# A change to a kernel

A Trainium2 kernel in raw Bass. Each change is traced through the code before it is run; then its result is given, and at the end why.

## The inputs

From the reference program:

~~~python
D_MODEL = 1024
BATCH = 1
SEQ = 128
DEPTH = 1
DEC_BATCH = 1
DEC_SEQ = 512
PAST_LEN = 256
GRID_W = 64
N_HEADS = 8
HEAD_DIM = 64
V_HEAD_DIM = 2 * HEAD_DIM
Q_WIDTH = N_HEADS * 2 * HEAD_DIM
ATTN_WIDTH = N_HEADS * V_HEAD_DIM
ROPE_AXIS_DIM = HEAD_DIM // 2
ROPE_BASE = 10000.0
Q_BLOCK = 128
CHUNK = 128
GMLP_WIDTH = D_MODEL
N_GMLP_GROUPS = 8
GMLP_GROUP_DIM = GMLP_WIDTH // N_GMLP_GROUPS
N_EXPERTS = 16
EC_CAPACITY_FACTOR = 2
D_EXPERT = 2048
IN_WIDTH = 2 * Q_WIDTH + ATTN_WIDTH + 2 * GMLP_WIDTH + 2 * D_MODEL
EPS = 1e-6
kernel_name = "hybrid_diffattn_gmlp_ecmoe_prefix_step"
_drawn_inputs = setup_inputs
def setup_inputs(seed: int = 0) -> dict:
    key = jax.random.key(seed)
    ks = jax.random.split(key, 32)
    f32 = jnp.float32
    nrm = lambda k, shape, s: jax.random.normal(k, shape, f32) * s
    D = D_MODEL
    return {
        'x_prompt': nrm(ks[0], (BATCH, SEQ, D), 1.0),
        'x_sample': nrm(ks[1], (DEC_BATCH, DEC_SEQ, D), 1.0),
        'cache_k': nrm(ks[2], (DEC_BATCH, DEPTH, PAST_LEN, N_HEADS, 2, HEAD_DIM), 1.0),
        'cache_v': nrm(ks[3], (DEC_BATCH, DEPTH, PAST_LEN, N_HEADS, V_HEAD_DIM), 1.0),
        'c': nrm(ks[4], (DEC_BATCH, D), 1.0),
        'c_ctx': nrm(ks[5], (D,), 1.0),
        'w_ada': nrm(ks[6], (DEPTH, D, 6 * D), D ** -0.5),
        'b_ada': nrm(ks[7], (DEPTH, 6 * D), 0.02),
        'norm1_g': 1.0 + nrm(ks[8], (DEPTH, D), 0.02),
        'norm2_g': 1.0 + nrm(ks[9], (DEPTH, D), 0.02),
        'w_in': nrm(ks[10], (DEPTH, D, IN_WIDTH), D ** -0.5),
        'q_norm_g': 1.0 + nrm(ks[11], (DEPTH, HEAD_DIM), 0.02),
        'k_norm_g': 1.0 + nrm(ks[12], (DEPTH, HEAD_DIM), 0.02),
        'lambda_q1': nrm(ks[13], (DEPTH, HEAD_DIM), 0.1),
        'lambda_k1': nrm(ks[14], (DEPTH, HEAD_DIM), 0.1),
        'lambda_q2': nrm(ks[15], (DEPTH, HEAD_DIM), 0.1),
        'lambda_k2': nrm(ks[16], (DEPTH, HEAD_DIM), 0.1),
        'subln_g': 1.0 + nrm(ks[17], (DEPTH, V_HEAD_DIM), 0.02),
        'gmlp_ln_g': 1.0 + nrm(ks[18], (DEPTH, GMLP_WIDTH), 0.02),
        'gmlp_ln_b': nrm(ks[19], (DEPTH, GMLP_WIDTH), 0.02),
        'w_spatial': nrm(ks[20], (DEPTH, N_GMLP_GROUPS, CHUNK, CHUNK), CHUNK ** -0.5),
        'b_spatial': 1.0 + nrm(ks[21], (DEPTH, N_GMLP_GROUPS, CHUNK), 0.02),
        'w_out': nrm(ks[22], (DEPTH, D, D), D ** -0.5),
        'w_router': nrm(ks[23], (DEPTH, D, N_EXPERTS), D ** -0.5),
        'w_gate_e': nrm(ks[24], (DEPTH, N_EXPERTS, D, D_EXPERT), D ** -0.5),
        'w_up_e': nrm(ks[25], (DEPTH, N_EXPERTS, D, D_EXPERT), D ** -0.5),
        'w_down_e': nrm(ks[26], (DEPTH, N_EXPERTS, D_EXPERT, D), D_EXPERT ** -0.5),
    }
def setup_inputs(seed=0):
    import zlib
    import numpy as np
    out = dict(_drawn_inputs(seed))
    spreads = {}
    factors = {'norm1_g': 3.367,
     'norm2_g': 2.952,
     'q_norm_g': 8.0,
     'k_norm_g': 3.112,
     'lambda_q1': 4.781,
     'lambda_k1': 5.044,
     'lambda_q2': 4.768,
     'lambda_k2': 4.994,
     'subln_g': 3.882,
     'gmlp_ln_g': 5.567,
     'gmlp_ln_b': 5.296,
     'b_spatial': 4.607}
    for name, (base, spread) in spreads.items():
        noise = np.random.default_rng([zlib.crc32(name.encode()), seed]).standard_normal(out[name].shape)
        drawn = base * np.exp(spread * noise) if base else spread * noise
        out[name] = __import__('jax').numpy.asarray(drawn.astype(out[name].dtype))
    for name, factor in factors.items():
        out[name] = (out[name] * factor).astype(out[name].dtype)
    return out
~~~

## The kernel

This version passes the check below. Parts that the changes do not touch are left out, as marked.

~~~python
from contextlib import ExitStack
import numpy as np
import concourse.bass as bass
from concourse import mybir
F32 = mybir.dt.float32
F32R = mybir.dt.float32r
U32 = mybir.dt.uint32
ALU = mybir.AluOpType
ACT = mybir.ActivationFunctionType
AX = mybir.AxisListType
P = 128
D = 1024
KT = D // P
LAT = 512
CTX = 128
NL = LAT // P
NT = NL + CTX // P
# ... lines 18 to 23 left out
G = 8
E = 16
FE = 2048
CAP_L = 2 * LAT // E
# ... lines 28 to 32 left out
CW = 512
CK = 4
# ... lines 35 to 60 left out
    before = [m for m in range(n) if RAW_SLOT[m] == RAW_SLOT[n]]
# ... lines 62 to 74 left out
    before = [m for m in SPLIT[:SPLIT_AT[n]] if split_slot(m) == split_slot(n)]
# ... lines 76 to 87 left out
NROWS = 40 + 6 * KT
# ... lines 89 to 117 left out
def unit_groups(u):
    h, t = u // NT, u % NT
    own = groups_a(u - 2) if u >= 2 else []
# ... lines 121 to 143 left out
STRIP = 32
COLS_X = CAP_L + STRIP
PARTS_X = COLS_X // STRIP
QUARTER = D // 4
# ... lines 148 to 153 stand in the diff
PLACE = {t: p for p, t in enumerate(ORDER)}
def second_halves():
    first = ORDER[0]
    steps = [("C", 0), ("N", first, 0), ("W", first, 1), ("X", first, 0), ("X", ORDER[1], 0), ("N", first, 1), ("R", first)]
    for p in range(1, NL):
        t, before = ORDER[p], ORDER[p - 1]
        steps += [("X", before, 1), ("S", before), ("N", t, 0), ("W", t, 1), ("L", before), ("N", t, 1)]
        if p < NL - 1:
            steps += [("P", before), ("R", t), ("X", ORDER[p + 1], 0)]
# ... lines 163 to 177 stand in the diff
GROUP = [range(NL), range(NL, NT)]
# ... lines 179 to 187 stand in the diff
    before = [p for m, p in enumerate(P2[:n]) if bank2(m) == bank2(n)]
    return before[-1] if before else None
def emptier(p):
    return "act" if p[0] == "X" else "context" if p[0] == "W" and p[1] == NL else "dve"
# ... lines 192 to 194 left out
def constants():
    half = HD // 4
# ... lines 197 to 202 left out
    sin = np.zeros((TOK, HD), np.float32)
    cos[:LAT] = np.cos(ang)
    sin[:LAT] = np.sin(ang) * sign
    rope = np.stack([a.reshape(NT, P, HD).transpose(1, 0, 2) for a in (cos, sin)], axis=1)
    ident = np.eye(P, dtype=np.float32)
    hilo = np.zeros((P, 2), np.float32)
    for strip in range(4):
        hilo[32 * strip:32 * strip + 2] = np.eye(2, dtype=np.float32)
# ... lines 211 to 217 stand in the diff
        return nc.dram_tensor(name, shape, F32, kind="Internal").ap()
    q_d, k_d, v_d = (scratch(n, [TOK, D]) for n in ("q_scr", "k_scr", "v_scr"))
    xn_d = [scratch("xn_scr_l", [LAT, D]), scratch("xn_scr_c", [CTX, D])]
    gate_d = scratch("gate_scr", [2, 2, D])
    w_ada = A["w_ada"].rearrange("z k n -> (z k) n")
    w_in = A["w_in"].rearrange("z k n -> (z k) n")
    w_out = A["w_out"].rearrange("z k n -> (z k) n")
    w_gate = A["w_gate_e"].rearrange("z e (k p) n -> (z e) p k n", p=P)
# ... lines 226 to 249 left out
    def expert_buffer(i):
        return raw_slot(EXPERT_SLOT[i % NEX]).rearrange("p a n -> p (a n)")
# ... lines 252 to 254 left out
    def place(name, shape, dt=F32, offset=None):
        size = 4 * int(np.prod(shape[1:]))
        o = at[0] if offset is None else offset
        assert o + size <= end, (name, o + size - end)
        if offset is None:
            at[0] += (size + 31) // 32 * 32
        return nc.alloc_sbuf_tensor_at(name, list(shape), dt, offset=o)
# ... lines 262 to 269 left out
    ident = place("ident_sb", [P, P])
# ... lines 271 to 275 left out
    root = place("root", [P, 40])
    rstd = place("rstd", [P, 40])
    newton = place("newton", [P, 40])
# ... lines 279 to 285 stand in the diff
    wspT = place("wspT", [P, G, P])
    bstat = place("bstat", [P, NT, 2, 6])
    mv = place("mv", [P, NT, 2])
# ... lines 289 to 295 left out
    WORK = at[0]
# ... lines 297 to 302 left out
    rows = place("rows", [NROWS, P], offset=WORK + 4 * NT * D + 4096)
# ... lines 304 to 346 left out
    x2 = place("x2", [P, NT, D], offset=WORK)
# ... lines 348 to 358 left out
    older = place("older", [P, E])
# ... lines 360 to 362 left out
    gate_l = place("gate_l", [2 * E, 2 * CAP_L])
    idx_ul = place("idx_ul", [2 * E, CAP_L], U32)
    idx_fl = place("idx_fl", [2 * E, 2 * CAP_L])
    gate_r = place("gate_r", [2 * E, 2 * CAP_L])
    idx_rl = place("idx_rl", [2 * E, 2 * CAP_L])
    gate_x = place("gate_x", [E, CAP_C])
    gate_sx = place("gate_sx", [E, 4, STRIP])
    idx_ux = place("idx_ux", [E, CAP_C], U32)
# ... lines 371 to 376 stand in the diff
    amp_x = place("amp_x", [P, KT, COLS_X])
    shift_x = place("shift_x", [P, KT, COLS_X])
    gate2_l = place("gate2_l", [P, CW])
# ... lines 380 to 382 left out
    xm = place("xm", [P, KT, COLS_X])
    assert at[0] <= LOW
    at[0] = KEEP
    xe = place("xe", [P, KT, COLS_X])
    hT = place("hT", [P, 3, FE // P, STRIP])
    sg = place("sg", [P, 3, CW])
# ... lines 389 to 394 stand in the diff
    assert at[0] <= WORK - 512
    xg = place("xg", [P, PARTS_X, QUARTER], offset=WORK)
    xt = place("xt", [P, PARTS_X, KT, STRIP], offset=WORK + 4 * COLS_X * KT)
# ... lines 398 to 400 left out
    bank_all = nc.alloc_psum_tensor("banks", [P, 8, CW], F32)
    def bank(i):
        return bank_all[:, i, :]
    with ctx:
        def sem(name):
            return ctx.enter_context(nc.semaphore(name))
        def sems(names):
            return [sem(n) for n in names.split()]
        raw_in = [sem(f"raw_in{i}") for i in range(NRAWE + NOWN)]
        hi_done, lo_done, chunk_read = sems("hi_done lo_done chunk_read")
        dve_self, pool_self = sems("dve_self pool_self")
        rows_in, const_in, lam_in, wsp_in, ln_in, wr_in = sems("rows_in const_in lam_in wsp_in ln_in wr_in")
        x_load = [sem(f"x_load{t}") for t in range(NT)]
        rowsT_done, cols_ready, cond_ready, lam_sums, lam_exps = sems("rowsT_done cols_ready cond_ready lam_sums lam_exps")
        var_ready, log_ready, root_done = sems("var_ready log_ready root_done")
        ssum_ready, xn_ready, amp_ready, h_hi_ready, h_ready, k_hi, k_lo = sems("ssum_ready xn_ready amp_ready h_hi_ready h_ready k_hi k_lo")
        ada_done, m4_ready, conv_done, conv_ready = sems("ada_done m4_ready conv_done conv_ready")
        grow_out = [sem(f"grow_out{i}") for i in range(2)]
        piece_done, piece_out_act, piece_out_dve = sems("piece_done piece_out_act piece_out_dve")
        tab_ready, wspT_done, wspT_ready = sems("tab_ready wspT_done wspT_ready")
        sq_free, rstd_ready, swp_ready, qk_ready = sems("sq_free rstd_ready swp_ready qk_ready")
        qk_out = [sem(f"qk_out{i}") for i in range(2)]
        stage_out = [sem(f"stage_out{i}") for i in range(NSTAGE)]
        stage_mul, zn_pre, zn_ready = sems("stage_mul zn_pre zn_ready")
        qk_in, v_in = sem("qk_in"), [sem(f"v_in{i}") for i in range(2)]
        half_done, gate_out, gate_mul = sems("half_done gate_out gate_mul")
        tr_done, qk_hi = sems("tr_done qk_hi")
        tr_emptied = {"qk": sem("qk_lo"), "a": sem("aT_ready")}
        sc_done, max_done, exp_done = ([sem(f"{n}{i}") for i in range(2)] for n in ("sc_done", "max_done", "exp_done"))
        a_done, pv_done, o_ready, osq_ready, og_ready = sems("a_done pv_done o_ready osq_ready og_ready")
        merged, mhi_ready, gate1_in, x2_first, x2_ready, x2_sq, xn2_ready, x2_out = sems("merged mhi_ready gate1_in x2_first x2_ready x2_sq xn2_ready x2_out")
        xn_out = [sem(f"xn_out{i}") for i in range(2)]
        x2_in = [sem(f"x2_in{t}") for t in range(NT)]
        p2_done, p2_emptied, p2_out_act, p2_out_context, rstd2_ready, wrs_ready, ones_ready = sems("p2_done p2_emptied p2_out_act p2_out_context rstd2_ready wrs_ready ones_ready")
        p2_out = {"dve": p2_emptied, "act": p2_out_act, "context": p2_out_context}
# ... lines 436 to 442 stand in the diff
        block = ctx.enter_context(nc.Block(no_gpsimd_drain=True))
        def qk_parts(h, first, ps):
            p = h % 2
# ... lines 446 to 453 left out
        def wait_read(eng, n):
            b = n // 2
            kind, j = BLOCKS[b]
            if kind == "wo":
                eng.wait_ge(p2_done, P2.index(("W", ORDER[-1] if j else NT - 1, j)) + 1)
# ... lines 459 to 465 left out
        def wait_emptied(eng, step):
            who, count = emptied_piece2(P2.index(step))
            eng.wait_ge(p2_out[who], count)
        @block.sync
        def _(sp):
# ... lines 471 to 477 left out
            def load_expert(i):
                slot = EXPERT_SLOT[i]
                sp.dma_start(expert_buffer(i), expert_source(0, i)).then_inc(raw_in[slot], 16)
# ... lines 481 to 485 left out
            for i, name in enumerate(["lambda_q1", "lambda_k1", "lambda_q2", "lambda_k2"]):
                sp.dma_start(lamv[:, i, :], A[name].broadcast_to([P, HD])).then_inc(lam_in, 16)
            sp.dma_start(g_sub[:, :], A["subln_g"].broadcast_to([P, VD])).then_inc(lam_in, 16)
            for i, name in enumerate(["q_norm_g", "k_norm_g"]):
                sp.dma_start(tab[:, i, :, :, :].rearrange("p a t d -> p (a t d)"), A["rope"]).then_inc(lam_in, 16)
                sp.dma_start(gain[:, i, :], A[name].broadcast_to([P, HD])).then_inc(lam_in, 16)
            sp.dma_start(w_sp[:, :, :], A["w_spatial"].rearrange("z g p q -> p (z g) q")).then_inc(wsp_in, 16)
            sp.dma_start(w_r[:, :, :], A["w_router"].rearrange("z (k p) e -> p (z k) e", p=P)).then_inc(wr_in, 16)
# ... lines 494 to 527 left out
            for i in range(2):
                sp.dma_start(gate1[:, i, :], gate_d[i, 0:1, :].broadcast_to([P, D])).then_inc(gate1_in, 16)
            for t in range(NT):
                sp.wait_ge(merged, t + 1)
                sp.dma_start(x2[:, t, :], x_l[:, t, :] if t < NL else x_c[:, 0, :]).then_inc(x2_in[t], 16)
# ... lines 533 to 539 left out
            def store_tile(t):
                p = PLACE[t]
                sp.wait_ge(x2_ready, p + 1)
                sp.dma_start(y_l[:, t, :] if t < NL else y_c[:, 0, :], x2[:, t, :]).then_inc(x2_out if t < NL else x2c_out, 16)
                sp.wait_ge(xn2_ready, p + 1)
                sp.dma_start(xn_d[0][t * P:(t + 1) * P, :] if t < NL else xn_d[1], xn[p % 2][:, :]).then_inc(xn_out[p % 2], 16)
            for t in range(NL):
                store_tile(t)
            sp.wait_ge(p2_done, P2.index(("W", NL, 0)) + 1)
            for i in range(3, 7):
                load_expert(i)
            sp.wait_ge(p2_done, P2.index(("W", NL, 1)) + 1)
# ... lines 552 to 558 stand in the diff
                sp.dma_start(gate2_l[CAP_L * i:CAP_L * i + CAP_L, :], gate_d[0, 1:2, CW * i:CW * i + CW].broadcast_to([CAP_L, CW])).then_inc(gate2_in, 16)
            for i in range(4):
                c = slice(CW // 2 * i, CW // 2 * i + CW // 2)
                sp.dma_start(gate2_c[STRIP * i:STRIP * i + STRIP, :], gate_d[1, 1:2, c].broadcast_to([STRIP, CW // 2])).then_inc(gate2_in, 16)
            def expert_loads(e, last):
                for i in range(EC):
# ... lines 565 to 570 left out
                    sp.wait_ge(chunk_read, e * EC + (i + 1))
                    sp.dma_start(expert_buffer(j % EC), src).then_inc(raw_in[EXPERT_SLOT[j % NEX]], 16)
# ... lines 573 to 577 left out
        def _(act):
# ... lines 579 to 590 left out
            for i, name in enumerate(["c", "c_ctx", "norm1_g", "norm2_g"]):
                v = A[name]
                flat = v.rearrange("(k p) -> k p", p=P) if len(v.shape) == 1 else v.rearrange("z (k p) -> (z k) p", p=P)
                act.dma_start(rows[8 * i:8 * i + 8, :], flat).then_inc(rows_in, 16)
            act.dma_start(rows[32:40, :], A["b_spatial"].rearrange("z g p -> (z g) p")).then_inc(rows_in, 16)
            act.dma_start(rows[40:NROWS, :], A["b_ada"].rearrange("z (k p) -> (z k) p", p=P)).then_inc(rows_in, 16)
            act.dma_start(ident[:, :], A["ident"]).then_inc(rows_in, 16)
            def take_ada(a):
# ... lines 599 to 602 left out
                nc.scalar.activation(m4[:, i % 2, :], bank(ada_bank(a)), ACT.Copy).then_inc(m4_ready, 1)
# ... lines 604 to 618 left out
            def first_hi(k):
                n = 2 * FIRST_K
                act.wait_ge(raw_in[RAW_SLOT[n]], raw_count(n))
                nc.scalar.activation(w_hi[:, split_slot(n), k], raw_slot(RAW_SLOT[n])[:, k], ACT.Copy).then_inc(*((k_hi, 1) if k < CK - 1 else (hi_done, 1)))
# ... lines 623 to 626 left out
            act.dma_start(hilo[:, :], A["hilo"]).then_inc(const_in, 16)
            act.dma_start(pick[:, :, :].rearrange("p a b -> p (a b)"), A["pick"]).then_inc(const_in, 16)
            act.dma_start(b12[:, :], A["b_ada"].rearrange("z (a n) -> (z a) n", n=CW)).then_inc(const_in, 16)
            act.dma_start(quarter[:, :], A["quarter"]).then_inc(quarter_in, 16)
# ... lines 631 to 745 left out
            for u in range(NU):
                own, qk = unit_groups(u)
# ... lines 748 to 836 left out
        def _(dve):
# ... lines 838 to 971 left out
            nc.vector.tensor_reduce(lam[:, 0:2], lamv[:, :, :].rearrange("p (a b) d -> p a b d", b=2)[:, :, 0, :], axis=AX.X,
                                    op=ALU.add).then_inc(lam_sums, 1)
            spatial(0)
            for b in range(FIRST_K, FIRST_B):
# ... lines 976 to 1001 left out
                if (kind, j) == ("v", 1):
# ... lines 1003 to 1005 left out
                    nc.vector.tensor_scalar(var[:, 0:NT], mv[:, :, 1], EPS, None, ALU.add).then_inc(var_ready, 1)
# ... lines 1007 to 1030 left out
                if b == SPATIAL_AFTER:
                    for i in range(2 * NT):
# ... lines 1033 to 1037 left out
                        nc.vector.tensor_tensor(w, bank(n % RING).rearrange("p (g c) -> p g c", c=P), bias, ALU.add).then_inc(piece_out_dve, 1)
                    dve.wait_ge(piece_out_dve, emptied_before(PIECE_AT["sp", 2 * NT - 1] + 1, "dve"))
            link(amplitude(amp2, 3, 24, 0, KT))
            def combine(u):
# ... lines 1042 to 1048 left out
                nc.vector.scalar_tensor_tensor(out=p_0[:, p, 0:nk], in0=p_1[:, p, 0:nk], scalar=rin[:, 1:2], in1=p_0[:, p, 0:nk],
                                               op0=ALU.mult, op1=ALU.add).then_inc(a_done, 1)
            def gated(m):
# ... lines 1052 to 1057 left out
                nc.vector.scalar_tensor_tensor(out=w, in0=gate_s[:, t, :], scalar=1.0, in1=w, op0=ALU.add, op1=ALU.mult).then_inc(gate_mul, 1)
            def router_weights():
# ... lines 1060 to 1063 left out
                nc.vector.tensor_reduce(cpart[:, :, :], w_rc[:, :, :, :].rearrange("p c k e -> p c e k"), axis=AX.X, op=ALU.add).then_inc(wrs_ready, 1)
# ... lines 1065 to 1080 left out
            def heads_ask(first, last):
                c = slice(first * H, last * H)
                dve.wait_ge(osq_ready, NU - NT + last)
                nc.vector.tensor_scalar(var[:, c], var[:, c], 1.0 / VD, EPS, ALU.mult, ALU.add).then_inc(var_ready, 1)
# ... lines 1085 to 1088 left out
            for u in range(NU):
                own, qk = unit_groups(u)
# ... lines 1091 to 1117 left out
            def piece2(step):
                n = P2.index(step)
                dve.wait_ge(p2_done, n + 1)
                return bank(bank2(n))
            def output_half(t, half):
# ... lines 1123 to 1125 left out
                ps = piece2(("W", t, half))
                c = slice(half * CW, (half + 1) * CW)
                s = (t + half) % 2
                own = xw[:, s * CW:s * CW + CW]
# ... lines 1130 to 1154 stand in the diff
                    nc.vector.memset(gate_sx[:, :, :], 0.0)
                    link(nc.vector.memset(idx_sx[:, :, :], 0.0))
                    nc.vector.tensor_copy(cst[:, :, :].rearrange("p c e -> p (c e)"), piece2(("C", t, 0))[:, 0:2 * E]).then_inc(p2_emptied, 1)
                    wait_emptied(dve, ("C", t, 0))
# ... lines 1159 to 1172 left out
                elif what == "T":
                    for half in range(2):
# ... lines 1175 to 1177 left out
                        nc.vector.tensor_tensor(m_lo[:, t, c, :], ps.rearrange("p (k t) -> p k t", k=4), m_hi[:, t, c, :],
                                                ALU.subtract).then_inc(p2_emptied, 1)
                elif what == "W":
                    if t < NL:
                        output_half(t, half[0])
                elif what == "V":
                    output_half(NL, t)
# ... lines 1185 to 1192 stand in the diff
                    part = newton[:, 24 + t:25 + t]
                    if half[0] == 0:
                        link(nc.vector.tensor_scalar(part, newton[:, 8 + t:9 + t], 1.0 / D, EPS, ALU.mult, ALU.add))
                    else:
                        nc.vector.tensor_scalar(var[:, t:t + 1], newton[:, 16 + t:17 + t], 1.0 / D, part, ALU.mult, ALU.add).then_inc(var_ready, 1)
                elif what == "R":
                    finish_rsqrt(1, t, (rstd2_ready, PLACE[t] + 1))
                elif what == "L":
                    g = LG_PLACE[t]
                    nc.vector.scalar_tensor_tensor(out=lg[:, g, :], in0=piece2((what, t, 0))[:, 0:E], scalar=rstd[:, t:t + 1], in1=cst[:, int(t == NL), :],
                                                   op0=ALU.mult, op1=ALU.add).then_inc(p2_emptied, 1)
# ... lines 1204 to 1206 left out
                elif what == "U":
# ... lines 1208 to 1211 left out
                    nc.vector.tensor_tensor(lg[:, g, :], lg[:, g, :], rst[:, g, 3:4].broadcast_to([P, n, E]), ALU.mult).then_inc(aff_ready, 1)
                elif what == "A":
                    ps = piece2((what, t, 0))
                    if t == 0:
                        nc.vector.tensor_copy(affL[0][:, :], ps[0:2 * E, 0:LAT // 2]).then_inc(p2_emptied, 1)
                    else:
                        nc.vector.tensor_copy(affC[0][:, :], ps[0:E, 0:CTX]).then_inc(p2_emptied, 1)
                    wait_emptied(dve, (what, t, 0))
                elif what == "K":
# ... lines 1221 to 1229 left out
                    elif latent:
                        nc.vector.tensor_copy(gate_l[:, CAP_L:], gate_l[:, 0:CAP_L])
                        nc.vector.tensor_copy(twice(gate_r), again(gate_l[:, 0:CAP_L][:, ::-1])).then_inc(top_ready, 1)
# ... lines 1233 to 1235 left out
                    else:
# ... lines 1237 to 1241 left out
                        last.then_inc(idx_ready, 1)
                elif what == "J" and t == 0:
# ... lines 1244 to 1247 left out
                    nc.vector.tensor_scalar(others[:, :], chosen[:, :], -1.0, 1.0, ALU.mult, ALU.add)
                    nc.vector.tensor_tensor(gate_l2[:, :], gate_a, older[:, :], ALU.max).then_inc(p2_emptied, 1)
                    wait_emptied(dve, (what, t, 0))
                elif what == "J":
                    ps = piece2((what, t, 0))
                    idx_a, idx_b = ps[:, 0:E], ps[:, 3 * E:4 * E]
                    nc.vector.tensor_tensor(chosen[:, :], idx_a, chosen[:, :], ALU.mult)
# ... lines 1255 to 1260 stand in the diff
                    last.then_inc(p2_emptied, 1)
                elif what == "F":
                    ps = piece2(("F", 0, 0))
                    nc.vector.tensor_scalar(idx_g[2][:, :], ps[:, 0:E], 4.0, quarter[:, 0:1], ALU.mult, ALU.add).then_inc(idxg_ready, 1)
                    for i in range(4):
# ... lines 1266 to 1272 stand in the diff
            wait_emptied(dve, P2[-1])
            def col(a, x):
                return a[:, x:x + 1] if isinstance(x, int) else a[:, bass.ds(x, 1)]
            def gated_output(e, first, last):
                if last:
                    dve.wait_ge(context_done, 1)
                else:
                    dve.wait_ge(chunk_read, e * EC + EC)
# ... lines 1281 to 1291 left out
            def expert(e, first, last):
                for n, part in enumerate(PARTS):
                    if n < 2:
                        dve.wait_ge(up_done, e * 2 + (n + 1))
                    else:
                        dve.wait_ge(chunk_read, e * EC + ES)
                    dve.wait_ge(sg_ready, e * 3 + (n + 1))
                    in_turn = lambda a: a.rearrange("p (f j a) -> p f a j", j=STRIP, a=2)
                    nc.vector.tensor_tensor(hid[:, part, :].rearrange("p (f a j) -> p f a j", j=STRIP, a=2), in_turn(bank(3 + part)),
                                            in_turn(sg[:, part, :]), ALU.mult).then_inc(hid_ready, 1)
                    if n != 1:
                        dve.wait_ge(hid_ready, e * 3 + (n + 1))
                        parts = slice(2, 3) if part == 2 else slice(0, 2)
                        nc.vector.transpose(hT[:, parts, :, :].rearrange("p a f t -> p (a f t)"),
# ... lines 1306 to 1312 stand in the diff
                expert(e, False, False)
            expert(E - 1, False, True)
        @block.gpsimd
        def _(pool):
# ... lines 1317 to 1326 left out
            def swapped_part(i):
# ... lines 1328 to 1332 left out
                nc.gpsimd.tensor_tensor(v, v, rstd[:, 0:8 * NT].unsqueeze(2).broadcast_to([P, 8 * NT, HD]), ALU.mult).then_inc(pool_self, 1)
# ... lines 1334 to 1353 left out
            for b in range(4, FIRST_B):
# ... lines 1355 to 1364 left out
                if (kind, j) == ("zv", 0):
# ... lines 1366 to 1368 left out
                    pool.dma_start(ln_g[:, :], A["gmlp_ln_g"].broadcast_to([P, D])).then_inc(ln_in, 16)
                    pool.dma_start(ln_b[:, :], A["gmlp_ln_b"].broadcast_to([P, D])).then_inc(ln_in, 16)
                if kind == "v":
                    for t in range(NT):
                        if j == 1:
                            pool.wait_ge(zn_pre, t + 1)
                            nc.gpsimd.tensor_tensor(ob[:, t, :], ob[:, t, :], ln_b[:, :], ALU.add).then_inc(zn_ready, 1)
# ... lines 1376 to 1382 left out
            for u in range(NU):
                h, t = u // NT, u % NT
                pool.wait_ge(o_ready, u + 1)
# ... lines 1386 to 1395 stand in the diff
                pool.wait_ge(yeg_ready, 2 * e + 1)
                if e >= 1:
                    pool.wait_ge(yc_added, 64 * e)
                for i in range(4):
                    pool.indirect_dma_start(y_quarter, bass.IndirectOffsetOnAxis(ap=idx_c[i][:, e:e + 1], axis=0),
                                            yeg_c[STRIP * i:STRIP * i + CAP_C, :], None, compute_op=ALU.add).then_inc(yc_added, 16)
                pool.wait_ge(yeg_ready, 2 * e + 2)
                if e >= 1:
                    pool.wait_ge(yl_added, 16 * e)
# ... lines 1405 to 1424 stand in the diff
                scatter(e)
            pool.wait_ge(yl_added, 16 * E)
            pool.wait_ge(yc_added, 64 * E)
        @block.tensor
        def _(pe):
# ... lines 1430 to 1477 left out
            nc.tensor.transpose(bank(7)[:, 0:NROWS], rows[:, :], ident[0:NROWS, 0:NROWS]).then_inc(rowsT_done, 1)
            pe.wait_ge(cond_ready, 1)
            def meanwhile(count, b):
                for _ in range(count):
                    nc.tensor.transpose(bank(b)[:, 0:P], ident[:, :], ident[:, :])
            def first_products(kk, tiles):
                n = 2 * FIRST_K + kk // CK
                if tiles[0] == 0:
                    pe.wait_ge(*((k_lo, kk + 1) if kk < CK - 1 else (lo_done, kk // CK + 1)))
# ... lines 1487 to 1644 left out
            for u in range(NU):
                own, qk = unit_groups(u)
# ... lines 1647 to 1662 left out
            def piece2(step):
                n = P2.index(step)
                before = before_on_bank2(n)
                if before is not None:
                    wait_emptied(pe, before)
                return bank(bank2(n))
            def finished(step, last):
                assert P2[made[0]] == step, (made[0], step)
                made[0] += 1
                last.then_inc(p2_done, 1)
            def output_part(step, first, last_k):
                _, t, j = step
                b = FIRST_WO + j
                if first == 0:
                    piece2(step)
                ps = bank(bank2(P2.index(step)))
                for kk in range(first, last_k):
                    n, k = 2 * b + kk // CK, kk % CK
                    if j == 0 and k == 0:
                        wait_emptied(pe, ("T", t, kk // CK))
                    if t == (ORDER[0] if j else 0) and k == 0:
                        pe.wait_ge(lo_done, SPLIT_AT[n] + 1)
                    last = split3(ps, m_hi[:, t, kk, :], m_lo[:, t, kk, :], w_hi[:, split_slot(n), k, :],
                                  w_lo[:, split_slot(n), k, :], kk == 0, kk == KT - 1)
                if last_k == KT:
                    finished(step, last)
            for s in range(2):
                pe.wait_ge(exp_done[s], NU)
# ... lines 1691 to 1697 stand in the diff
                        ps = piece2((what, t, half))
                        for i in range(4):
                            k = 4 * half + i
# ... lines 1701 to 1709 stand in the diff
                        pe.wait_ge(x2_ready, PLACE[t] + 1)
                    ps = piece2((what, t, half))
                    for i in range(4):
                        k = 4 * half + i
                        last = nc.tensor.transpose(ps[:, i * P:(i + 1) * P], x2[:, t, k * P:(k + 1) * P], ident[:, :])
                    finished((what, t, half), last)
                elif what == "L":
# ... lines 1717 to 1719 left out
                    for k in range(KT):
                        if k % 4 == 0:
                            wait_emptied(pe, ("X", t, k // 4))
# ... lines 1723 to 1739 left out
                elif what == "J":
# ... lines 1741 to 1745 left out
                    nc.tensor.transpose(ps[:, 0:2 * E], a[:, :], ident[0:2 * E, 0:2 * E])
                    last = nc.tensor.transpose(ps[:, 2 * E:4 * E], b[:, :], ident[0:2 * E, 0:2 * E])
                    finished((what, t, 0), last)
                elif what == "F":
                    pe.wait_ge(idx_ready, 1)
                    ps = piece2((what, t, 0))
# ... lines 1752 to 1757 stand in the diff
                    ps = piece2((what, t, 0))
# ... lines 1759 to 1770 stand in the diff
                    done = nc.tensor.matmul(out(i), left(i), right(i), start=first, stop=last)
                return done
            def strip(b, i, width):
                return bank(b)[STRIP * i:STRIP * i + STRIP, 0:width]
            def hidden_part(b, part, k, w):
                squares = w.rearrange("p (f s j) -> p s f j", s=4, j=2 * STRIP)
                return in_strips(lambda i: strip(b + part, i, CW).rearrange("p (f j) -> p f j", j=2 * STRIP),
                                 lambda i: xe[:, k, STRIP * part:STRIP * part + STRIP], lambda i: squares[:, i], k == 0, k == KT - 1)
# ... lines 1779 to 1783 left out
                                 lambda i: w[:, CW * (i // 2):CW * (i // 2) + CW], f == 0, f == FE // P - 1)
            def down_rows(f):
                return expert_buffer(ES + f // 2)[:, D * (f % 2):D * (f % 2) + D]
            def first_gate():
# ... lines 1788 to 1803 stand in the diff
                        last = down(f, down_rows(f))
                    return last
                for i in range(EC - ES):
# ... lines 1807 to 1817 left out
            def expert(e, first, last_e):
                if first:
                    first_gate()
                for i in range(KT if first else 0, ES):
                    if not first and i == 0:
                        pe.wait_ge(xe_ready, e * 2 + 2)
# ... lines 1824 to 1829 left out
                    last.then_inc(chunk_read, 1)
# ... lines 1831 to 1841 left out
                for f in range(FE // P):
# ... lines 1843 to 1847 left out
                    if f % 2 == 1:
                        last.then_inc(chunk_read, 1)
# ... lines 1850 to 1871 left out
~~~

## The check

Each version is built for the chip and then run in the instruction-level simulator with its race detector on. The run must end, and the outputs must be finite and agree with the reference within bounds. A version can fail by a data race, a semaphore race, a deadlock, NaN or inf, wrong values, a read of memory that it has not written, or a refusal by the build. The simulator fills memory that was never written with NaN and refuses most reads of bytes that still belong to an earlier tile.

## Change 1, to the kernel above

~~~diff
--- before.py
+++ after.py
@@ -148,6 +148,7 @@
 PARTS = (2, 0, 1)
 AHEAD = 6
 LAST_AHEAD = 2
+FIRST_CONTEXT = 2
 EXPERT_SLOT = [2, 0, 1] + [NRAWE + i for i in range(4, 8)] + list(range(NRAW, NRAWE)) + [NRAWE + 2, NRAWE + 3]
 NEX = len(EXPERT_SLOT)
 ORDER = list(range(NT))
@@ -163,15 +164,16 @@
     last = ORDER[NL - 1]
     return steps + [("X", last, 1), ("R", last), ("P", before), ("L", last), ("P", last), ("U", 0), ("A", 0), ("S", last)]
 def context_behind():
-    steps = [("W", NL, 0), ("W", NL, 1), ("D", 0)] + [("K", i) for i in range(CAP_L // 8)] + [("J", 0), ("J", 1), ("G", 0)]
+    steps = [("W", NL, 0), ("W", NL, 1), ("D", 0)] + [("K", i) for i in range(CAP_L // 8)] + [("J", 0), ("J", 1)]
     steps += [("V", 0), ("V", 1), ("N", NL, 0), ("X", NL, 0), ("N", NL, 1), ("X", NL, 1), ("R", NL), ("S", NL), ("L", NL), ("P", NL)]
-    return steps + [("E", 0), ("U", 1), ("A", 1), ("K", CAP_L // 8), ("K", CAP_L // 8 + 1), ("F", 0), ("E", 1)]
+    return steps + [("U", 1), ("A", 1), ("K", CAP_L // 8), ("K", CAP_L // 8 + 1), ("E", 0), ("Y", 0), ("Z", 0), ("F", 0), ("G", 0)]
 STEPS = [("M", 0), ("T", 0), ("O", 0), ("Q", 0), ("B", 0), ("Q", 1), ("M", 1), ("W", 0, 0), ("T", 1), ("H", 0), ("M", 2), ("T", 2), ("M", 3), ("W", 1, 0), ("T", 3), ("M", 4),
          ("W", 2, 0), ("T", 4), ("B", 1), ("W", 3, 0), ("B", 2)] + second_halves() + context_behind()
 BEFORE = {("T", 2): ("W", 1, 0), ("T", 3): ("W", 2, 0), ("T", 4): ("W", 3, 0), ("A", 0): ("W", NL, 0)}
 BEFORE.update({("X", ORDER[p - 1], 1): ("W", ORDER[p], 1) for p in range(1, NL)})
 SQUARES = [step[1:] for step in STEPS if step[0] == "N"]
-MEANWHILE = {"J": 16, "E": 8}
+MEANWHILE = {"J": 16, "X": 12, "E": 8}
+AHEAD_OF_A = 1
 EARLY_TILES = 1
 ROUTER_UNIT = 5
 LG_PLACE = [0, 2, 1, 3, 4]
@@ -179,9 +181,10 @@
 def pieces_of(step):
     if step[0] in "WX":
         return [step]
-    return [(step[0], step[1], i) for i in range({"C": 1, "T": 2, "L": 1, "A": 1, "J": 1, "F": 1, "G": 1}.get(step[0], 0))]
+    return [(step[0], step[1], i) for i in range({"C": 1, "T": 2, "L": 1, "A": 1, "J": 1, "F": 1, "G": 1, "Y": 1, "Z": 1}.get(step[0], 0))]
 P2 = [p for step in STEPS for p in pieces_of(step)]
-P2_BANK = {("L", NL, 0): 5, ("A", 1, 0): 6, ("F", 0, 0): 7}
+P2_BANK = {("L", NL, 0): 5, ("Y", 0, 0): 4, ("Z", 0, 0): 3, ("G", 0, 0): 3, ("A", 1, 0): 5, ("F", 0, 0): 4}
+ROW_BANK = (7, 6)
 def bank2(n):
     return P2_BANK.get(P2[n], n % RING)
 def before_on_bank2(n):
@@ -211,7 +214,7 @@
     pick = np.zeros((P, 12, 2), np.float32)
     for a in range(12):
         pick[a, a] = 1.0
-    quarter = np.repeat(np.arange(4, dtype=np.float32), P // 4)[:, None]
+    quarter = np.stack([np.repeat(np.arange(4, dtype=np.float32), P // 4), np.arange(P, dtype=np.float32)], axis=1)
     return {"rope": rope.reshape(P, -1), "ident": ident, "hilo": hilo, "pick": pick.reshape(P, -1), "quarter": quarter}
 def trunk_program(nc, A, O_y, O_ys, O_k, O_v):
     def scratch(name, shape):
@@ -279,7 +282,7 @@
     lam = place("lam", [P, 8])
     w_r = place("w_r", [P, KT, E])
     g_sub = place("g_sub", [P, VD])
-    quarter = place("quarter_sb", [P, 1])
+    quarter = place("quarter_sb", [P, 2])
     KEEP = at[0]
     tab = place("tab", [P, 2, 2, NT, HD])
     gain = place("gain", [P, 2, HD])
@@ -371,6 +374,9 @@
     idx_fx = place("idx_fx", [E, CAP_C])
     idx_sx = place("idx_sx", [E, 4, STRIP])
     assert at[0] <= WORK - 512
+    xrow = place("xrow", [CAP_L, D], offset=WORK)
+    first_row = place("first_row", [E, P], offset=WORK - 4 * NT * CW + 2048)
+    chosen_x = place("chosen_x", [P, STRIP], offset=WORK - 4 * NT * CW + 2560)
     spread = place("spread", [P, 2, P], offset=WORK - 4 * NT * CW + 1024)
     at[0] = MID
     raw_x = place("raw_x", [P, NRAWX, CK, CW])
@@ -389,6 +395,7 @@
     hid = place("hid", [P, 3, CW])
     idx_g = [place(f"idx_g{g}", [P, E], U32) for g in range(PARTS_X)]
     idx_l = place("idx_l", [P, E], U32)
+    idx_row = place("idx_row", [CAP_L, E], U32)
     idx_c = [place(f"idx_c{i}", [CAP_C, E], U32) for i in range(4)]
     gate_l2 = place("gate_l2", [P, E])
     gate_c4 = place("gate_c4", [P, E])
@@ -436,7 +443,9 @@
         lgb_ready, lge_ready, aff_ready, top_ready, idx_ready, idxg_ready = sems("lgb_ready lge_ready aff_ready top_ready idx_ready idxg_ready")
         ampx_ready, xg_in, xt_done, xm_done = sems("ampx_ready xg_in xt_done xm_done")
         quarter_in, older_ready, spread_ready = sems("quarter_in older_ready spread_ready")
-        xtc_done, xmc_done, xec_ready, x2c_out = sems("xtc_done xmc_done xec_ready x2c_out")
+        xec_ready, x2c_out = sems("xec_ready x2c_out")
+        xrow_in, xrow_done, xrow_mul, row_ready = sems("xrow_in xrow_done xrow_mul row_ready")
+        first_ready = sem("first_ready")
         xe_ready, sg_ready, up_done, hid_ready, ht_ready = sems("xe_ready sg_ready up_done hid_ready ht_ready")
         yeg_ready, gate2_in = sems("yeg_ready gate2_in")
         context_done, latent_done, yl_added, yc_added = sems("context_done latent_done yl_added yc_added")
@@ -552,7 +561,7 @@
             for i in range(7, 10):
                 load_expert(i)
             store_tile(NL)
-            sp.wait_ge(xg_in, 16 * (PARTS_X - 1))
+            sp.wait_ge(xrow_in, 16)
             for i in range(10, NEX):
                 load_expert(i)
             for i in range(2):
@@ -1130,25 +1139,29 @@
                 nc.vector.tensor_tensor(own, ps, gate1[:, int(t == NL), c], ALU.mult).then_inc(p2_emptied if t < NL else p2_out_context, 1)
                 wait_emptied(dve, ("W", t, half))
                 nc.vector.tensor_tensor(x2[:, t, c], x2[:, t, c], own, ALU.add).then_inc((x2_first, x2_ready)[half], 1)
-            def tokens_modulated(e, half, groups):
+            def tokens_modulated(e, half):
                 if half == 0:
-                    dve.wait_ge(xg_in, e * (16 * PARTS_X) + 16 * groups[-1] + 16)
+                    dve.wait_ge(xg_in, e * (16 * PARTS_X))
                 c = slice(half * 4 * STRIP, (half + 1) * 4 * STRIP)
                 k = slice(4 * half, 4 * half + 4)
-                g, own = slice(groups[0], groups[-1] + 1), slice(STRIP * groups[0], STRIP * groups[-1] + STRIP)
-                nc.vector.transpose(xt[:, g, k, :].rearrange("p g k t -> p g (k t)"), xg[:, g, c]).then_inc(xt_done, 1)
-                dve.wait_ge(xt_done, e * 2 + (half + 1))
-                parts = lambda a: a[:, k, own].rearrange("p k (g t) -> p k g t", t=STRIP)
-                nc.vector.tensor_tensor(parts(xm), xt[:, g, k, :].rearrange("p g k t -> p k g t"), parts(amp_x), ALU.mult).then_inc(xm_done, 1)
-                dve.wait_ge(xm_done, e * 2 + (half + 1))
+                nc.vector.transpose(xt[:, :, k, :].rearrange("p g k t -> p g (k t)"), xg[:, :, c]).then_inc(xt_done, 1)
+                dve.wait_ge(xt_done, e * 2 + (half - 1))
+                parts = lambda a: a[:, k, :].rearrange("p k (g t) -> p k g t", t=STRIP)
+                nc.vector.tensor_tensor(parts(xm), xt[:, :, k, :].rearrange("p g k t -> p k g t"), parts(amp_x), ALU.mult).then_inc(xm_done, 1)
+                dve.wait_ge(xm_done, e * 2 + (half - 1))
+                nc.vector.tensor_tensor(xe[:, k, :], xm[:, k, :], shift_x[:, k, :], ALU.add).then_inc(xe_ready, 1)
+            def first_latents_modulated(half):
+                k, own = slice(4 * half, 4 * half + 4), slice(0, CAP_L)
+                dve.wait_ge(xrow_done, half + 1)
+                rows = bank(ROW_BANK[half])[:, 0:CAP_L * 4].rearrange("p (k t) -> p k t", k=4)
+                nc.vector.tensor_tensor(xm[:, k, own], rows, amp_x[:, k, own], ALU.mult).then_inc(xrow_mul, 1)
+                dve.wait_ge(xrow_mul, half + 1)
                 nc.vector.tensor_tensor(xe[:, k, own], xm[:, k, own], shift_x[:, k, own], ALU.add).then_inc(xe_ready, 1)
             def first_context_modulated():
-                g, own = PARTS_X - 1, slice(CAP_L, COLS_X)
-                dve.wait_ge(xg_in, 16 * PARTS_X)
-                nc.vector.transpose(xt[:, g, :, :].rearrange("p k t -> p (k t)"), xg[:, g, :]).then_inc(xtc_done, 1)
-                dve.wait_ge(xtc_done, 1)
-                nc.vector.tensor_tensor(xm[:, :, own], xt[:, g, :, :], amp_x[:, :, own], ALU.mult).then_inc(xmc_done, 1)
-                dve.wait_ge(xmc_done, 1)
+                own = slice(CAP_L, COLS_X)
+                sums = piece2(("Z", 0, 0))[:, 0:KT * STRIP].rearrange("p (k t) -> p k t", k=KT)
+                nc.vector.tensor_tensor(xm[:, :, own], sums, amp_x[:, :, own], ALU.mult).then_inc(p2_emptied, 1)
+                wait_emptied(dve, ("Z", 0, 0))
                 nc.vector.tensor_tensor(xe[:, :, own], xm[:, :, own], shift_x[:, :, own], ALU.add).then_inc(xec_ready, 1)
             for what, t, *half in STEPS:
                 if what == "C":
@@ -1185,8 +1198,11 @@
                 elif what == "E" and t == 0:
                     dve.wait_ge(ampx_ready, 4)
                     for half in range(2):
-                        tokens_modulated(0, half, range(PARTS_X - 1))
-                elif what == "E":
+                        first_latents_modulated(half)
+                elif what == "Y":
+                    dve.wait_ge(quarter_in, 16)
+                    nc.vector.tensor_scalar(chosen_x[:, :], piece2(("Y", 0, 0))[:, 0:STRIP], quarter[:, 1:2], rstd[:, NL:NT], ALU.is_equal, ALU.mult).then_inc(p2_emptied, 1)
+                elif what == "Z":
                     first_context_modulated()
                 elif what == "N":
                     dve.wait_ge(x2_sq, SQUARES.index((t, half[0])) + 1)
@@ -1255,6 +1271,7 @@
                     link(nc.vector.scalar_tensor_tensor(out=others[:, :], in0=idx_b, scalar=float(LAT // 2), in1=others[:, :], op0=ALU.add, op1=ALU.mult))
                     nc.vector.tensor_tensor(older[:, :], chosen[:, :], others[:, :], ALU.add).then_inc(older_ready, 1)
                     dve.wait_ge(older_ready, 1)
+                    nc.vector.tensor_copy(idx_row[:, :], older[0:CAP_L, :]).then_inc(row_ready, 1)
                     for i in range(2):
                         rows = slice(CAP_L * i, CAP_L * i + CAP_L)
                         last = nc.vector.tensor_scalar(idx_l[rows, :], older[rows, :], 2.0, float(i), ALU.mult, ALU.add)
@@ -1266,7 +1283,6 @@
                         nc.vector.tensor_scalar(idx_c[i][:, :], ps[0:CAP_C, 0:E], 4.0, float(i), ALU.mult, ALU.add)
                     nc.vector.tensor_copy(gate_c4[:, :], ps[:, E:2 * E]).then_inc(p2_emptied, 1)
                 elif what == "G":
-                    dve.wait_ge(quarter_in, 16)
                     ps = piece2(("G", 0, 0))
                     nc.vector.tensor_scalar(idx_g[0][:, :], ps[:, 0:E], 4.0, quarter[:, 0:1], ALU.mult, ALU.add).then_inc(idxg_ready, 1)
                     nc.vector.tensor_scalar(idx_g[1][:, :], ps[:, E:2 * E], 4.0, quarter[:, 0:1], ALU.mult, ALU.add).then_inc(p2_emptied, 1)
@@ -1306,7 +1322,7 @@
                                             hid[:, parts, :].rearrange("p a n -> p (a n)")).then_inc(ht_ready, 1)
                 if not last:
                     for half in range(2):
-                        tokens_modulated(e + 1, half, range(PARTS_X))
+                        tokens_modulated(e + 1, half)
                 gated_output(e, first, last)
             expert(0, True, False)
             with dve.Fori(1, E - 1) as e:
@@ -1386,10 +1402,10 @@
                 w = o_t[:, t, h * P:(h + 1) * P]
                 nc.gpsimd.tensor_tensor(w, w, g_sub[:, :], ALU.mult).then_inc(og_ready, 1)
             def gather(e, groups):
-                if e >= 1:
-                    pool.wait_ge(xt_done, 2 * e)
+                if e >= 2:
+                    pool.wait_ge(xt_done, 2 * e - 2)
                 if e == 1:
-                    pool.wait_ge(xtc_done, 1)
+                    pool.wait_ge(xrow_done, 2)
                 for g in groups:
                     pool.indirect_dma_start(xg[:, g, :], None, xn_quarter[g // (PARTS_X - 1)], bass.IndirectOffsetOnAxis(ap=idx_g[g][:, e:e + 1], axis=0)).then_inc(xg_in, 16)
             def scatter(e):
@@ -1405,20 +1421,19 @@
                 pool.indirect_dma_start(y_half, bass.IndirectOffsetOnAxis(ap=idx_l[:, e:e + 1], axis=0), yeg_l[:, :], None,
                                         compute_op=ALU.add).then_inc(yl_added, 16)
             pool.wait_ge(merged, NT)
+            nc.gpsimd.tensor_copy(first_row[:, :], ident[0:E, 0:1].broadcast_to([E, P])).then_inc(first_ready, 1)
             for g in range(2):
                 nc.gpsimd.tensor_copy(spread[:, g, :].rearrange("p (q t) -> p q t", q=4),
                                       ident[:, STRIP * g:STRIP * g + STRIP].unsqueeze(1).broadcast_to([P, 4, STRIP])).then_inc(spread_ready, 1)
             for i in range(2):
                 pool.wait_ge(xn_out[i], 16 * (NL // 2))
             pool.wait_ge(x2_out, 16 * NL)
-            pool.wait_ge(idxg_ready, 1)
-            wait_emptied(pool, ("G", 0, 0))
-            gather(0, range(PARTS_X - 1))
+            pool.wait_ge(row_ready, 1)
+            pool.indirect_dma_start(xrow[:, :], None, xn_d[0], bass.IndirectOffsetOnAxis(ap=idx_row[:, 0:1], axis=0)).then_inc(xrow_in, 16)
             pool.wait_ge(xn_out[PLACE[NL] % 2], 16 * (NL // 2 + 1))
             pool.wait_ge(x2c_out, 16)
-            pool.wait_ge(idxg_ready, 2)
             wait_emptied(pool, ("F", 0, 0))
-            gather(0, range(PARTS_X - 1, PARTS_X))
+            wait_emptied(pool, ("G", 0, 0))
             for e in range(E):
                 if e + 1 < E:
                     gather(e + 1, range(PARTS_X))
@@ -1691,7 +1706,7 @@
             def stage_step(step):
                 what, t, *half = step
                 if step in BEFORE:
-                    output_part(BEFORE[step], 0, CK)
+                    output_part(BEFORE[step], 0, AHEAD_OF_A if what == "A" else CK)
                 if what == "T":
                     pe.wait_ge(merged, t + 1)
                     for half in range(2):
@@ -1701,9 +1716,11 @@
                             last = nc.tensor.transpose(ps[:, i * P:(i + 1) * P], o_t[:, t, k * P:(k + 1) * P], ident[:, :])
                         finished((what, t, half), last)
                 elif what == "W":
-                    output_part(step, CK if step in BEFORE.values() else 0, KT)
+                    output_part(step, AHEAD_OF_A if step == BEFORE["A", 0] else CK if step in BEFORE.values() else 0, KT)
                 elif what == "X":
                     half = half[0]
+                    if (t, half) == (NL, 0):
+                        meanwhile(MEANWHILE["X"], ROW_BANK[0])
                     if half == 0:
                         pe.wait_ge(x2_first, t + 1)
                     else:
@@ -1752,6 +1769,28 @@
                     nc.tensor.transpose(ps[:, 0:E], idx_sx[:, :, :].rearrange("e a t -> e (a t)"), ident[0:E, 0:E])
                     last = nc.tensor.transpose(ps[:, E:2 * E], gate_sx[:, :, :].rearrange("e a t -> e (a t)"), ident[0:E, 0:E])
                     finished((what, t, 0), last)
+                elif what == "E" and t == 0:
+                    meanwhile(MEANWHILE["E"], ROW_BANK[0])
+                    pe.wait_ge(xrow_in, 16)
+                    for k in range(KT):
+                        for i in range(4):
+                            c = QUARTER * i + STRIP * k
+                            last = nc.tensor.matmul(bank(ROW_BANK[k // 4])[STRIP * i:STRIP * i + STRIP, CAP_L * (k % 4):CAP_L * (k % 4) + CAP_L], xrow[:, c:c + STRIP],
+                                                    ident[0:CAP_L, 0:CAP_L], start=True, stop=True)
+                        if k % 4 == 3:
+                            last.then_inc(xrow_done, 1)
+                elif what == "Y":
+                    pe.wait_ge(first_ready, 1)
+                    pe.wait_ge(idx_ready, 1)
+                    ps = piece2((what, t, 0))
+                    last = nc.tensor.matmul(ps[:, 0:STRIP], first_row[:, :], idx_sx[:, 0, :], start=True, stop=True)
+                    finished((what, t, 0), last)
+                elif what == "Z":
+                    wait_emptied(pe, ("Y", 0, 0))
+                    ps = piece2((what, t, 0))
+                    for k in range(KT):
+                        last = nc.tensor.matmul(ps[:, STRIP * k:STRIP * k + STRIP], x2[:, NL, k * P:(k + 1) * P], chosen_x[:, :], start=True, stop=True)
+                    finished((what, t, 0), last)
                 elif what == "G":
                     pe.wait_ge(spread_ready, 2)
                     pe.wait_ge(older_ready, 1)
@@ -1759,12 +1798,11 @@
                     for g in range(2):
                         last = nc.tensor.matmul(ps[:, g * E:(g + 1) * E], spread[:, g, :], older[:, :], start=True, stop=True)
                     finished((what, t, 0), last)
-            late = [("A", 1), ("F", 0)]
+            late = [("Y", 0), ("Z", 0), ("F", 0), ("G", 0)]
             for step in STEPS:
                 if step not in late:
                     stage_step(step)
-            meanwhile(MEANWHILE["E"], 7)
-            for step in (("X", NL, 1), ("W", NL, 1), ("G", 0, 0)):
+            for step in (("X", NL, 1), ("W", NL, 1), ("A", 1, 0)):
                 wait_emptied(pe, step)
             def in_strips(out, left, right, first, last):
                 for i in range(4):
@@ -1788,16 +1826,21 @@
                 for i in range(KT):
                     if i in (0, 4):
                         pe.wait_ge(xe_ready, i // 4 + 1)
+                    if i == 0:
+                        stage_step(("Y", 0))
                     if i == 1:
-                        stage_step(("A", 1))
-                    if i == 4:
-                        stage_step(("F", 0))
+                        stage_step(("Z", 0))
                     pe.wait_ge(*expert_loaded(0, i))
                     for part in range(2):
-                        hidden_part(0, part, i, expert_buffer(i))
-                pe.wait_ge(xec_ready, 1)
-                for i in range(KT):
-                    hidden_part(0, 2, i, expert_buffer(i)).then_inc(chunk_read, 1)
+                        last = hidden_part(0, part, i, expert_buffer(i))
+                    if i == FIRST_CONTEXT:
+                        pe.wait_ge(xec_ready, 1)
+                    if i >= FIRST_CONTEXT:
+                        for j in range(i + 1) if i == FIRST_CONTEXT else [i]:
+                            hidden_part(0, 2, j, expert_buffer(j)).then_inc(chunk_read, 1)
+                    if i == FIRST_CONTEXT:
+                        stage_step(("F", 0))
+                        stage_step(("G", 0))
             def last_down(e):
                 def down_chunk(down, i):
                     for f in (2 * i, 2 * i + 1):
~~~

### Trace

1. The diff in order.
- `FIRST_CONTEXT = 2`; `context_behind` moves G to the end and adds Y and Z. `AHEAD_OF_A = 1`.
- `P2_BANK`: Y and F in bank 4, Z and G in bank 3, A1 in bank 5. `ROW_BANK = (7, 6)`.
- `quarter` becomes [P, 2]. New `xrow`, `first_row`, `chosen_x`, `idx_row`.
- New semaphores xrow_in, xrow_done, xrow_mul, row_ready, first_ready; xtc_done and xmc_done go.
- Sync: loads 10 and up wait xrow_in instead of xg_in.
- Vector: `tokens_modulated` counts shift; new `first_latents_modulated`; Y and Z branches.
- Pool: gather waits shift; gather(0) becomes one row gather.
- Tensor: E, Y, Z branches; late list; waits before expert 0; `first_gate` interleaves Y, Z, F, G.

2. Do the shifted counts agree? CAP_L = 64, COLS_X = 96, PARTS_X = 3. gather(0) is gone, so gather(1) brings xg_in to 48 and `e * (16 * PARTS_X)` at e = 1 is 48. xt_done first rises at e = 1: half 0 makes it 1 and the wait is 2 + (0 - 1) = 1; half 1 gives 2 and 2. At e = 8 the values are 15 and 16; at e = 15, 29 and 30. xm_done follows the same counts. xe_ready still gets 2 from expert 0, then 2 each. The pool waits `2 * e - 2` from e = 2: both transposes of e - 1. The counts agree.

3. Is xrow safe at WORK? It covers 4096 bytes: x2 tile 0, xg (3072 bytes) and part of xt. The row gather waits `x2_out` 16 * NL, both xn_out, and row_ready, which follows J1. gather(1) waits `xrow_done` 2, so the transposing matmuls have read xrow; xt is first written after xg_in 48. x2[:, NL], which Z reads, starts at WORK + 16384, beyond xt's end at WORK + 6144. Loads 10 and up were not ordered after the context store's completion in the passing code either, so that tile is not newly exposed to them by the printed waits. No overlap remains here.

4. Does the feature layout agree between E and Z? E puts xrow column 256i + 32k + j on partition 32i + j, chunk k, the layout the old gather and 32x32 transpose made from the same xn rows. Z puts x2 feature 128k + p on partition p, which is the order of `w_gate`'s `(k p) n -> p k n`. Both fit if xn is stored permuted, as the old path required. Its writing lines are left out.

5. Values of Y and Z: `first_row[e, p]` is 1 only for e = 0, so the product broadcasts expert 0's 32 index slots. `is_equal` with quarter column 1 (0 to 127) and `mult` by `rstd[:, NL:NT]` give a selection times rstd. The padding slots name token 0, with gate zero. One PSUM tensor input and two fp32 pointer scalars on VectorE are legal. `quarter_in` is now waited at Y, before F and G use it. idx_sx is covered by idx_ready, first_row by first_ready.

6. Does the finish order hold? P2 counts to A0 = 31, W(NL,0) = 32, W(NL,1) = 33, J0 34, J1 35, X 36 and 37, L 38, A1 39, Y 40, Z 41, F 42, G 43. TensorE runs Y at i = 0, Z at i = 1, F and G at i = 2, matching the assert. Z's output empties into xec_ready, which is awaited before F. `chunk_read` gets three increments at i = 2, then one per chunk: eight. No cycle: VectorE reaches Y after E, and E needs only xrow_done.

7. Banks 7 and 6: E writes them without `piece2`. RING is left out. If it is 8, A0 and L3 are their last users, both emptied by VectorE before the K steps whose results J needs. VectorE's first half waits xrow_done 1 and reads bank 7 while TensorE writes bank 6: separate banks. Down products come after ht_ready. These banks close.

8. Banks 3 and 4 within the late group: Y waits for the earlier user of bank 4; F waits Y emptied; G waits Z emptied, both through `before_on_bank2`. Good on entry.

9. And on exit? Expert 0's up product goes to banks 3 to 5: VectorE multiplies `in_turn(bank(3 + part))`. VectorE reads F's bank 4 with `tensor_scalar(idx_c[i], ps[0:CAP_C, 0:E], ...)` and `gate_c4`, and G's bank 3 into idx_g[0] and idx_g[1]. Which TensorE wait follows those reads before up starts at i = 8? The old list waited ("G", 0, 0) before any expert matmul; the new list is X(NL,1), W(NL,1), A1, all earlier than F and G. After `stage_step(("G", 0))`, first_gate has only `expert_loaded` waits for i = 3 to 7, and those are DMA semaphores.

10. Can another wait carry it? `xe_ready` reached 2 at E, before F. `xec_ready` precedes F. The `not first` branch is skipped for expert 0. The weight loads of Sync for expert 0's gate and up do not depend on VectorE's F or G. The pool does wait both emptied, but only for gather(1), and TensorE does not wait for that before up of expert 0. hid_ready and ht_ready come after up. The six lines 1824 to 1829 are left out; the earlier code needed no such wait there, since its F lay in bank 7 and its G was awaited before the gate.

11. Consequence: TensorE may write bank 3 or 4 in up chunk 8 while VectorE still reads G or F there. The Trainium skill (PSUM page) says two engines on one bank and quadrant must be kept apart by semaphores, and that collision is not arbitrated. Five gate chunks make the overlap late in time, but time is not an ordering.

12. Pool's dropped idxg_ready waits: waiting F and G emptied covers idx_g[0] to idx_g[2], since VectorE is a strict FIFO and the emptied increments sit on idx_g[1]'s own write or on instructions later than the writes of idx_g[0] and idx_g[2]. This closes.

13. Weighing: counts, layout, operands and row banks hold. The one open place is the reuse of banks 3 and 4 by expert 0's up product with no printed wait on F and G emptied. The forecast is a PSUM data race there; some doubt stays because of the left-out lines.

Verdict before the run: it fails with a data race (chance of passing: 40 in 100).

### Result

The version failed with a data race.

~~~text
PsumBankConflict: PSUM bank conflict (core 0): PE WRITE(banks) and the earlier DVE READ(banks) both use PSUM bank 3, partitions 0-31, and nothing orders them: the earlier instruction is DVE instruction #753 and engine PE is only synchronized with DVE instructions through #745.
Prior Instruction I-3287 : DVE TensorScalarPtr out=[dt.uint32@idx_g1_165_set:[[16, 128], [1, 16]]] in=[dt.float32@banks_set+1552:[[4096, 128], [1, 16]], 4, dt.float32@quarter_sb_70_set:[[2, 128], [1, 1]]] op0=AluOpType.mult reverse0=False op1=AluOpType.add reverse1=False apply_transpose=False is_tensor_scalar_addr=False is_scalar_tensor_tensor=False is_tensor_tensor_scan=False negate_second_output=False  update:S[p2_emptied]++1
Current Instruction I-8167 :  PE Matmult out=[dt.float32@banks_set+1536:[[4096, 32], [1, 512]]] in=[dt.float32@raw_x_152_set+2048:[[6144, 128], [256, 8], [1, 64]], dt.float32@xe_160_set:[[768, 128], [1, 32]]] start_tensor_calc=True stop_tensor_calc=False tile_size=(128, 32) tile_position=(0, 0) 
~~~

## Trying a fix

Step 9 found this fault. DVE #753 is G's second read, into idx_g1; the current Matmult is the starting up product for part 0, at element 1536 of banks, bank 3. PE is synchronized only through #745. A wait on G emptied before up also covers F's bank 4.

~~~diff
--- before.py
+++ after.py
@@ -1842,4 +1842,5 @@
                         stage_step(("F", 0))
                         stage_step(("G", 0))
+                wait_emptied(pe, ("G", 0, 0))
             def last_down(e):
                 def down_chunk(down, i):
~~~

TensorE now waits for G's increment of p2_emptied after the gate and context products and before up. G is the last piece, and VectorE increments for F earlier, so both banks are covered. VectorE needs nothing from up before it empties G, so no cycle arises. The remaining risk is a second fault behind the first, in the reused bytes or counts of expert 1. Chance of passing: 84 in 100.

The patched version passed the check.

The pass confirms that the wait orders the reads of F and G before expert 0's up products; the patched version was not run on a chip. It cures the fault and keeps the new banks and placement. It gives up any overlap of up with G's emptying. A wait right after `stage_step(("G", 0))` would also order them, but would hold back the later gate products too.

## Why change 1 failed

The deciding rule, from the message and the Trainium skill's PSUM page, is that two engines on one bank and quadrant need ordering. In the passing kernel F was in bank 7, and G was awaited before any expert matmul. By that page a real overlap on a chip raises an error and corrupts data; five gate chunks lie between, so an overlap is possible rather than certain (not run).

The trace in hindsight. Step 9 decided it, and step 10 closed the other candidate waits. Step 9 was false in one detail: after G, `first_gate` also waits `xe_ready` 2 at i = 4; step 10's remark that `xe_ready` reached 2 at E, before F, shows that this wait covers neither read. Step 6's "E needs only xrow_done" leaves out VectorE's wait `dve.wait_ge(ampx_ready, 4)`, which the change did not add. Neither slip alters the verdict.

Step 7 rested on a guess that RING is 8, and step 4 on left-out lines for how xn is stored. Step 10's doubt over left-out lines is settled by the message, which shows TensorE synchronized with VectorE only up to a point before G's reads. The patched version's pass supports the closures of steps 2 to 8 and 12, in the simulator only. Bank 4, also named by the trace, is not in the message; no run showed a conflict there by itself.

To carry over. When a change moves staged PSUM pieces to other banks and later places in the TensorE stream, check for each piece not only the wait before its write but which TensorE wait covers its VectorE read before the next user of that bank, above all a user outside the piece bookkeeping.
